# A change to a kernel

A Trainium2 kernel in raw Bass. Each change is traced through the code before it is run; then its result is given, and at the end why.

## The inputs

From the reference program:

~~~python
D_MODEL = 2048
BATCH = 1
SEQ = 256
DEPTH = 1
CHUNK = 64
N_MIXERS = 4
CONV_KERNEL = 31
LN_EPS = 1e-5
RWKV_HEAD_DIM = 64
RWKV_HEADS = D_MODEL // RWKV_HEAD_DIM
DECAY_LORA = 96
AAA_LORA = 96
GATE_LORA = 256
GN_EPS = 64e-5
SHORT_KERNEL = 3
FOX_HEAD_DIM = 128
FOX_HEADS = D_MODEL // FOX_HEAD_DIM
Q_BLOCK = 128
D_FF = 4 * D_MODEL
RMS_EPS = 1e-6
HEAD_DIM = 128
N_GDN_HEADS = 8
N_MOBA_HEADS = 8
GDN_WIDTH = N_GDN_HEADS * HEAD_DIM
MOBA_WIDTH = N_MOBA_HEADS * HEAD_DIM
MIX_WIDTH = GDN_WIDTH + MOBA_WIDTH
IN_PROJ_WIDTH = 4 * GDN_WIDTH + 2 * N_GDN_HEADS + 3 * MOBA_WIDTH
GDN_CONV = 4
GDN_CHUNK = 64
MOBA_BLOCK = 256
MOBA_TOPK = 3
MOBA_Q_CHUNK = 64
REL_BUCKETS = 32
REL_MAX_DIST = 128
MEM_LEN = 256
N_XATTN_HEADS = 4
XATTN_WIDTH = N_XATTN_HEADS * HEAD_DIM
D_FF_2 = 5632
FFN_CONV = 3
EPS = 1e-6
NEG = -1e30
_drawn_inputs = setup_inputs
def setup_inputs(seed=0):
    out = dict(first_inputs(seed))
    for name, value in second_inputs(seed + 1).items():
        if name != "x":
            out[name + "_2"] = value
    return out
def setup_inputs(seed=0):
    import zlib
    import numpy as np
    out = dict(_drawn_inputs(seed))
    spreads = {}
    factors = {'norm1_g': 3.925,
     'norm2_g': 2.963,
     'cc_b_in': 3.185,
     'cc_ln_g': 3.297,
     'cc_ln_b': 3.362,
     'mix_norm_g_2': 3.254,
     'gdn_norm_g_2': 8.0,
     'moba_norm_g_2': 4.376,
     'xattn_norm_g_2': 8.0,
     'mem_norm_g_2': 8.0,
     'ffn_norm_g_2': 12.363,
     'ffn_conv_b_2': 18.167,
     'final_norm_g_2': 7.895}
    for name, (base, spread) in spreads.items():
        noise = np.random.default_rng([zlib.crc32(name.encode()), seed]).standard_normal(out[name].shape)
        drawn = base * np.exp(spread * noise) if base else spread * noise
        out[name] = __import__('jax').numpy.asarray(drawn.astype(out[name].dtype))
    for name, factor in factors.items():
        out[name] = (out[name] * factor).astype(out[name].dtype)
    return out
~~~

## The kernel

This version passes the check below. Parts that the changes do not touch are left out, as marked.

~~~python
from contextlib import ExitStack
import numpy as np
import concourse.bass as bass
from concourse import mybir
F32 = mybir.dt.float32
F32R = mybir.dt.float32r
ALU = mybir.AluOpType
ACT = mybir.ActivationFunctionType
AX = mybir.AxisListType
P = 128
T = 256
TT = T // P
D = 2048
KT = D // P
COLS = 512
CT = COLS // P
PAIR = COLS // 2
PT = PAIR // P
SLOT_K = 2
DFF = 8192
MLP_CHUNK = 1024
DFF2 = 5632
CONV_K = 31
GDN_K = 4
FFN_K = 3
HD = 128
NG = 8
NM = 8
NX = 4
CHUNK = 64
NCH = T // CHUNK
GW = NG * HD
NEG = -1e30
RAW = 4
SPLIT = 4
BUCKETS = 32
TURN_AFTER = 7
N_MLP = DFF // MLP_CHUNK
N_FFN = DFF2 // COLS
def rel_buckets(distance):
    max_exact = BUCKETS // 2
    nf = np.maximum(distance, 1).astype(np.float32)
    large = max_exact + (np.log(nf / np.float32(max_exact)) / np.float32(np.log(128 / max_exact))
# ... lines 44 to 50 stand in the diff
    i, j = np.arange(P)[:, None], np.arange(P)[None, :]
# ... lines 52 to 57 stand in the diff
    }
    out = {k: v.astype(np.float32) for k, v in out.items()}
    out["causal_neg"] = np.where(same & (i >= j), 0, NEG).astype(np.float32)
    i, j = i[:BLOCK], j[:, :BLOCK]
    blocks = [i == j]
    for n in range(1, 6):
        m = ((i >> n) == (j >> n)) & (((i >> (n - 1)) & 1) == 1) & (((j >> (n - 1)) & 1) == 0)
        blocks += [m, m.T] if n == 1 else [m.T]
    blocks = np.concatenate(blocks + [np.zeros((BLOCK, BLOCK), bool)], axis=1).astype(np.float32)
    for n in range(2):
        out[f"blocks_{n + 1}"] = np.tile(blocks[:, n * P:(n + 1) * P], (P // BLOCK, 1))
    return np.stack([out[k] for k in MASKS], axis=1)
def bucket_rows():
    distance = 255 - np.arange(BIAS_W)
    hot = (rel_buckets(np.maximum(distance, 0))[None, :] == np.arange(BUCKETS)[:, None]).astype(np.float32)
    neg = np.where(distance >= 0, 0, NEG).astype(np.float32)
    return hot, np.broadcast_to(neg, (NM, BIAS_W)).copy()
VECTORS = [("norm1_g", 16), ("norm2_g", 16), ("cc_b_in", 32), ("cc_dw_b", 16), ("cc_ln_g", 16),
           ("cc_ln_b", 16), ("cc_b_out", 16), ("final_g", 16), ("mix_norm_g_2", 16), ("gdn_norm_g_2", 1),
           ("moba_norm_g_2", 1), ("xattn_norm_g_2", 16), ("mem_norm_g_2", 16), ("ffn_norm_g_2", 16),
           ("ffn_conv_b_2", 44), ("final_norm_g_2", 16)]
FILTERS = [("cc_dw", 16, CONV_K), ("gdn_conv_w_2", 24, GDN_K), ("ffn_conv_w_2", 44, FFN_K)]
def columns():
    at, n = {}, 0
    for name, tiles in VECTORS:
        at[name] = n
        n += tiles
    for name, tiles, taps in FILTERS:
        at[name] = n
        n += tiles * taps
    return at, n
COL, N_COLS = columns()
class Signal:
    def __init__(self, handle, step=1):
        self.handle, self.step, self.count, self.values, self.rehearsing = handle, step, 0, {}, True
    def mark(self, *key):
        self.count += self.step
        if key:
            self.values[key] = self.count
        return self.handle, self.step
    def note(self, *key):
        self.values[key] = self.count
    def at(self, *key):
        if self.rehearsing:
            return self.handle, self.values.get(key, 1)
        return self.handle, self.values[key]
    def last(self):
        return self.handle, self.count
class Ring:
    def __init__(self, buffers):
        self.buffers, self.n, self.holder, self.place, self.given = buffers, 0, {}, {}, {}
    def take(self, *key):
        i = self.n % len(self.buffers)
        self.n += 1
        before = self.holder.get(i)
        self.holder[i], self.place[key] = key, i
        return self.buffers[i], self.given.get(before, [])
    def at(self, *key):
        return self.buffers[self.place.get(key, 0)]
# ... lines 117 to 170 left out
EARLY = KT // SLOT_K * 2
WARM = 5
WIDE_K = SLOT_K * COLS // PAIR
class Kernel:
    def __init__(self, nc, stack, dram):
        self.nc, self.stack, self.dram = nc, stack, dram
        self.signals = []
        self.pe_done, self.act_done, self.dve_done, self.pool_done = (
            self.new_signal(n) for n in ("pe_done", "act_done", "dve_done", "pool_done"))
        self.w_landed = [self.new_signal(f"w_landed{i}", 16) for i in range(RAW)]
        self.x_landed = [self.new_signal(f"x_landed{n}", 16) for n in range(KT // PT)]
        self.mem_landed = [self.new_signal(f"mem_landed{g}", 16) for g in range(CT)]
        self.w_early = [self.new_signal(f"w_early{i}", 16) for i in range(SPLIT)]
        self.landed = {n: self.new_signal(f"{n}_landed", 16) for n in (
            "masks", "columns", "more masks", "filters", "one_hot", "bias_neg", "rel_bias", "w_ba", "heads", "bias")}
        self.bias_stored, self.x_stored = self.new_signal("bias_stored", 16), self.new_signal("x_stored", 16)
        self.buffers()
        self.plan()
        self.rings = [self.acc, self.bank, self.sq, self.tmp, self.gate, self.glu, self.ffn_pad, self.ffn_gate] = [
            Ring(b) for b in (self.acc_buf, self.bank_buf, self.sq_buf, self.tmp_buf, self.gate_buf, self.glu_buf,
                              self.ffn_pad_buf, self.ffn_gate_buf)]
        self.rewind()
    def new_signal(self, name, step=1):
        self.signals.append(Signal(self.stack.enter_context(self.nc.semaphore(name)), step))
        return self.signals[-1]
    def sbuf(self, name, shape, dt=F32, stack=None):
        return (stack or self.stack).enter_context(self.nc.sbuf_tensor(name, shape, dt))[:]
    def psum(self, name, shape):
        return self.stack.enter_context(self.nc.psum_tensor(name, shape, F32))[:]
    def col(self, name, i, n=1):
        return self.cols[:, COL[name] + i:COL[name] + i + n]
    def m(self, name):
        return self.mask[:, MASKS.index(name), :]
    def block_mask(self, name):
        n = BLOCK_MASKS.index(name)
        at = n * BLOCK % P
        return self.m(f"blocks_{n * BLOCK // P + 1}")[:, at:at + BLOCK]
    def buffers(self):
        self.x = self.sbuf("x_residual", [P, KT, T])
        with ExitStack() as early:
            self.normed = self.sbuf("h_plain", [P, KT, T], F32, early)
        self.h = side_by_side(self.sbuf("h_operand", [P, KT, 2, T], F32R))
        self.mem_k = self.sbuf("mem_k", [P, NX, T])
        self.mem_v = self.sbuf("mem_v", [P, TT, NX * HD])
        self.w_raw = [self.sbuf(f"w_raw{i}", [P, SLOT_K, COLS]) for i in range(RAW)]
        with ExitStack() as early:
            self.mem_in = self.sbuf("mem_in", [P, KT, T], F32, early)
        self.w_hi = [self.sbuf(f"w_hi{i}", [P, SLOT_K, COLS], F32R) for i in range(SPLIT)]
        with ExitStack() as early:
            self.w_first = [self.sbuf(f"w_first{i}", [P, SLOT_K, COLS], F32, early) for i in range(SPLIT)]
        self.w_lo = [self.sbuf(f"w_lo{i}", [P, SLOT_K, COLS], F32R) for i in range(SPLIT)]
        self.sq_buf = [self.sbuf("squares", [P, CT, T])]
        self.tmp_buf = [self.sbuf(f"scratch{i}", [P, CT, T]) for i in range(2)]
        self.square_sum = [b.rearrange("p k t -> p (k t)") for b in self.tmp_buf]
        rows = self.sbuf("rows", [P, 2, T])
        self.row = {norm: rows[:, i % 2, :] for i, norm in enumerate(NORMS)}
        self.double_gain = self.sbuf("double_gain", [P, KT])
        self.mask = self.sbuf("masks", [P, len(MASKS), P])
        self.cols = self.sbuf("feature_columns", [P, N_COLS])
        self.eps = self.sbuf("epsilons", [P, 3])
        self.acc_buf = [self.psum(f"product{i}", [P, 2 * 512]) for i in range(2)]
        self.bank_buf = [self.psum(f"small{i}", [P, 512]) for i in range(4)]
        with ExitStack() as first:
            sb = lambda name, shape, dt=F32: self.sbuf(name, shape, dt, first)
            with ExitStack() as early:
                self.mem_scaled, self.squares = (self.sbuf(n, [P, KT, T], F32, early) for n in ("mem_scaled", "first_squares"))
            with ExitStack() as early:
                self.sbuf("below_conv_hi", [P, KT, T], F32R, early)
                conv_hi = self.sbuf("conv_hi", [P, KT, T], F32R, early)
            hidden = sb("mlp_hidden", [P, KT, 2, T], F32R)
            self.u = sb("conv_out", [P, KT, T])
            self.gate_buf = [sb(f"gate{i}", [P, PT, T]) for i in range(2)]
            self.glu_buf = [sb(f"glu{i}", [P, PT, CONV_K - 1 + T]) for i in range(3)]
            self.mean, self.mem_col = sb("mean", [P, T]), sb("mem_column", [P, TT])
            self.conv_operand = Operand(conv_hi, sb("conv_lo", [P, KT, T], F32R))
        first, second = (b.rearrange("p k t -> p (k t)") for b in self.tmp_buf)
        self.hot, self.neg, self.rel = first[0:BUCKETS, 0:BIAS_W], second[0:NM, 0:BIAS_W], second[0:BUCKETS, COLS:COLS + NM]
        self.inputs = [self.sbuf(f"heads{g}", [P, 4, CT, T]) for g in range(2)]
# ... lines 249 to 256 stand in the diff
            self.moba_small, self.moba_root = sb("moba_small", [P, NM, 3, TT]), sb("moba_root", [P, NM, TT])
            self.v_own = sb("moba_v", [P, TT, NM * HD])
            below_mid = 2 * NG + 8 * TT * NG + 3 * 2 * TT * NG + 3 * TT * NG + TT * 2 * NG + TT + NM * 3 * TT + NM * TT + TT * NM * HD
            self.work = sb("delta_work", [P, 5, TT, CT, P])
            self.state, self.ends = sb("state", [P, CT, HD]), sb("last_decay", [P, TT, 2, NG])
            self.pad = sb("conv_pad", [P, CT, GDN_K - 1 + T])
# ... lines 263 to 268 stand in the diff
        by_token = lambda x: x.rearrange("p k t -> p (k t)").rearrange("p (t h n) -> p t h n", t=TT, h=CT)
        self.v_beta = self.o = [by_token(x[:, 3]) for x in self.inputs]
        self.z_tok = [by_token(z) for z in self.z]
        self.mq, self.mk = self.q_t, self.k_t
        self.decay, self.a, self.a_t, self.u_t, self.qk_t = ([self.work[:, n, t] for t in range(TT)] for n in range(5))
        flat = lambda n: self.work[:, n].rearrange("p t h n -> p (t h n)")
        by_block = lambda x: x.rearrange("p (s t h n) -> p s t h n", t=TT, h=CT, n=BLOCK)
        self.inv_u = by_block(flat(0)[:, 0:CT * P])
        self.y = by_block(flat(0)[:, CT * P:CT * P + CT * P // 2])
        self.sums_by_row = flat(1)[:, 0:2 * T]
        self.qk_squares = [flat(n).rearrange("p (h t) -> p h t", h=CT) for n in (1, 2)]
        off = self.sq_buf[0].rearrange("p k t -> p (k t)")
        self.a_blocks, self.off = by_block(off[:, 0:CT * P]), by_block(off[:, CT * P:CT * P + CT * P // 2])
        self.kb, self.kd = (by_token(b) for b in self.tmp_buf)
        self.bias_sb = self.work[:, 0:2].rearrange("p a t h n -> p (a t h n)").rearrange("p (h j) -> p h j", h=NM)
        self.moba_e = [flat(2), flat(3), flat(4)]
        self.cross_q = self.inputs[0][:, 0]
        self.cross_e = [x.rearrange("p k t -> p (k t)") for x in (*(self.inputs[1][:, 1 + i] for i in range(3)), self.inputs[0][:, 1])]
        self.cross_small = self.inputs[1][:, 0].rearrange("p k t -> p (k t)")[:, 0:NX * 3 * TT].rearrange(
            "p (h a t) -> p h a t", h=NX, a=3)
        self.cross_col = self.inputs[1][:, 0].rearrange("p k t -> p (k t)")[:, NX * 3 * TT:NX * 3 * TT + TT]
        spare = self.inputs[1].rearrange("p a k t -> p (a k t)")
        wide = FFN_K - 1 + T
        self.ffn_pad_buf = [spare[:, i * CT * wide:(i + 1) * CT * wide].rearrange("p (k t) -> p k t", k=CT) for i in range(2)]
        self.ffn_gate_buf = [self.inputs[0][:, 2 + i] for i in range(2)]
        ct = MLP_CHUNK // P
        self.mlp_mid = [side_by_side(hidden[:, i * ct:(i + 1) * ct]) for i in range(2)]
        self.ffn_mid = [side_by_side(self.mid.both[:, i * CT:(i + 1) * CT]) for i in range(FFN_MID)]
        self.w_raw_wide, self.w_hi_wide, self.w_lo_wide = (
            [w.rearrange("p k n -> p (k n)").rearrange("p (k n) -> p k n", n=PAIR) for w in ws] for ws in (self.w_raw, self.w_hi, self.w_lo))
    def rewind(self):
        for s in self.signals:
            s.count = 0
        for r in self.rings:
            r.n, r.holder = 0, {}
        self.pe_beside, self.act_beside, self.dve_beside, self.pool_beside = (Threads() for _ in range(4))
    def plan(self):
        d = self.dram
        self.parts, self.slots, self.on_pool, self.order = [], {}, [], {}
        def product(key, name, col, pool, k0=0, n=D):
            first = len(self.parts)
            for r in range(k0, k0 + n, SLOT_K * P):
                self.parts.append([d[name][r:r + SLOT_K * P, col:col + COLS].rearrange("(k p) n -> p k n", p=P)])
            self.slots[key] = range(first, len(self.parts))
            self.on_pool += [pool and i % pool == 0 for i in self.slots[key]]
        def wide(key, name, col, k0=0, n=D, in_turn=False):
            steps, rows = [], range(k0, k0 + n, WIDE_K * P)
            for s, half in [(s, half) for s in range(len(rows)) for half in range(2)] if in_turn else [
                    (s, half) for half in range(2) for s in range(len(rows))]:
                steps.append((half, s, len(self.parts)))
                c = col + half * PAIR
                self.parts.append([d[name][rows[s]:rows[s] + WIDE_K * P, c:c + PAIR].rearrange("(k p) n -> p k n", p=P)])
                self.on_pool.append(False)
            self.order[key] = [(half, s, i, s == len(rows) - 1) for half, s, i in steps]
        for b in range(D // PAIR):
            first = len(self.parts)
            for r in range(0, D, SLOT_K * P):
# ... lines 326 to 345 left out
        for b in MOBA_BLOCKS:
            product(("moba", b), "w_in_2", 4 * GW + 2 * NG + b * COLS, 0)
        for g in range(2):
            product(("w_in", 3, g), "w_in_2", 3 * GW + g * COLS, 0)
        for half, b in W_OUT_ORDER:
            product(("w_out", half, b), "w_out_2", b * COLS, 0, half * GW, GW)
        wide(("xq",), "w_xq_2", 0)
        for b, half in XO_ORDER:
# ... lines 354 to 473 left out
    for half, s, i, last in k.order[key]:
# ... lines 475 to 498 left out
    for half, s, i, last in k.order[key]:
# ... lines 500 to 504 left out
    for half, s, i, last in k.order[key]:
# ... lines 506 to 510 left out
    for half, s, i, last in k.order[key]:
# ... lines 512 to 593 left out
def pe_total(k, pe, norm):
# ... lines 595 to 598 left out
    pe.matmul(bank[:, 0:T], k.m("ones"), k.square_sum[0][:, 0:T], start=True, stop=True).then_inc(*k.pe_done.mark("total", norm))
def act_row(k, act, norm, row_free):
# ... lines 601 to 603 left out
    act.activation(k.row[norm], k.bank.at("total", norm)[:, 0:T], ACT.Sqrt, bias=k.eps[:, 0:1], scale=1.0 / D).then_inc(
# ... lines 605 to 612 left out
        done = dve.scalar_tensor_tensor(out=out[:, t, :], in0=src[:, t, :], scalar=k.col(gain, g * CT + t), in1=k.row[norm],
                                        op0=ALU.mult, op1=ALU.mult)
# ... lines 615 to 634 left out
def dve_residual(k, dve, key, b, acc, before, bias=None):
# ... lines 636 to 641 left out
        done = dve.tensor_tensor(x, x, y, ALU.add)
# ... lines 643 to 651 left out
def act_prepare(k, act, norm, b, x, target_free, made, gain, half=None):
# ... lines 653 to 656 left out
        done = act.activation(x.hi[:, n, :], k.x[:, n, :], ACT.Copy, scale=gain_column(k, gain, n))
    done.then_inc(*k.act_done.mark("hi", norm, b, half))
    k.act_done.note("hi", norm, b)
def dve_prepare(k, dve, norm, b, gain, x, half=None):
    dve.wait_ge(*k.act_done.at("hi", norm, b, half))
    for n in tiles_of(b, half):
        done = dve.scalar_tensor_tensor(out=x.lo[:, n, :], in0=k.x[:, n, :], scalar=gain_column(k, gain, n),
                                        in1=x.hi[:, n, :].bitcast(F32), op0=ALU.mult, op1=ALU.subtract)
# ... lines 665 to 696 left out
def pool_conformer(k, pool):
    for i, v in enumerate([1e-6, 1e-5, 128e-6]):
        pool.memset(k.eps[:, i:i + 1], v).then_inc(*k.pool_done.mark("eps"))
    for buf in k.glu_buf:
        pool.memset(buf[:, :, 0:CONV_K - 1], 0.0).then_inc(*k.pool_done.mark("glu padded"))
def pe_sum_of_squares(k, pe, norm, n_before):
# ... lines 703 to 708 left out
    pe.matmul(bank[:, 0:T], k.m("ones"), k.squares[:, 0, :], start=True, stop=True).then_inc(*k.pe_done.mark("total", norm))
# ... lines 710 to 720 left out
def pe_conformer(k, pe):
# ... lines 722 to 725 left out
    def mem_column():
# ... lines 727 to 731 left out
        for t in range(TT):
            done = pe.transpose(bank[:, cut(t)], k.row["mem_norm"][:, cut(t)], k.m("identity"))
        done.then_inc(*k.pe_done.mark("mem column"))
        yield
    def bias_rows():
# ... lines 737 to 743 left out
        pe.matmul(bank[0:NM, 0:BIAS_W], k.rel, k.hot, start=True, stop=True).then_inc(*k.pe_done.mark("bias rows"))
        yield
    def add_to_mean(b):
# ... lines 747 to 749 left out
        for n in range(CT):
            t, rows = b * PT + n, slice(n * STRIP, (n + 1) * STRIP)
            done = pe.matmul(bank[rows, 0:T], k.m("ones")[:, 0:STRIP], k.u[:, t, :], start=b == 0, stop=b == D // PAIR - 2)
        if b == D // PAIR - 2:
            done.then_inc(*k.pe_done.mark("strips of mean"))
# ... lines 755 to 768 left out
    def sums_of_layer_norm():
# ... lines 770 to 774 left out
        for t in range(PT):
            done = pe.matmul(bank[:, 0:T], k.m("ones"), k.squares[:, t, :], start=t == 0, stop=t == PT - 1)
# ... lines 777 to 785 left out
    def mean():
        pe.wait_ge(*k.act_done.at("strips of mean"))
        pe.matmul(k.bank.at("mean")[:, T:2 * T], k.m("ones"), k.mean, start=True, stop=True).then_inc(*k.pe_done.mark("mean"))
# ... lines 789 to 795 left out
def act_conformer(k, act):
    d = k.dram
    act.dma_start(k.cols[:, 0:COL["cc_dw"]], d["feature_columns"][:, 0:COL["cc_dw"]]).then_inc(*k.landed["columns"].mark(0))
    act.wait_ge(*k.pool_done.at("eps"))
    act.activation(k.mem_col[:, 0:1], k.eps[:, 0:1], ACT.Sqrt).then_inc(*k.act_done.mark())
# ... lines 801 to 809 left out
    def root(norm):
        act.wait_ge(*k.pe_done.at("total", norm))
        act.activation(k.row[norm], k.bank.at("total", norm)[:, 0:T], ACT.Sqrt, bias=k.eps[:, 0:1], scale=1.0 / D).then_inc(
# ... lines 813 to 856 left out
    for b in range(D // PAIR):
# ... lines 858 to 863 left out
        if b == 6:
            act.wait_ge(*k.bias_stored.at("one row"))
            act.dma_start(d["bias_rows"][:, 1:, :], d["bias_rows"][:, 0:1, :].broadcast_to([NM, P - 1, BIAS_W])).then_inc(
# ... lines 867 to 878 left out
    act.wait_ge(*k.pe_done.at("strips of mean"))
    act.activation(k.mean, k.bank.at("mean")[:, 0:T], ACT.Copy).then_inc(*k.act_done.mark("strips of mean"))
# ... lines 881 to 888 left out
    act.activation(k.row["layer_norm"], k.bank.at("variance")[:, 0:T], ACT.Sqrt, bias=k.eps[:, 1:2], scale=1.0 / D).then_inc(
# ... lines 890 to 910 left out
def dve_conformer(k, dve):
# ... lines 912 to 925 left out
    def bias_rows():
        dve.wait_ge(*k.pe_done.at("bias rows"))
        dve.wait_ge(*k.landed["bias_neg"].at(0))
        dve.tensor_tensor(k.neg, k.neg, k.bank.at("bias rows")[0:NM, 0:BIAS_W], ALU.add).then_inc(*k.dve_done.mark("bias rows"))
# ... lines 930 to 1043 left out
        before = [k.act_done.at("squares", "norm1", b), k.x_landed[PT * b].at(0), k.x_landed[PT * b + 1].at(0)]
# ... lines 1045 to 1121 left out
        before = [k.dve_done.at("added", "w2", c - 1, b, half)] if c else [k.act_done.at("squares", "norm2", b)]
# ... lines 1123 to 1138 left out
def pe_two_norms(k, pe):
# ... lines 1140 to 1142 left out
    for n, name in enumerate(("mix_norm", "final1")):
        pe.wait_ge(*k.dve_done.at("sums", name))
        done = pe.matmul(bank[:, n * T:(n + 1) * T], k.m("ones"), k.square_sum[n][:, 0:T], start=True, stop=True)
    done.then_inc(*k.pe_done.mark("total", "mix_norm"))
    yield
def act_two_norms(k, act):
# ... lines 1149 to 1151 left out
    act.activation(r1, k.bank.at("total", "mix_norm")[:, 0:T], ACT.Sqrt, bias=k.eps[:, 0:1], scale=1.0 / D).then_inc(
        *k.act_done.mark("root", "final1"))
    act.wait_ge(*k.dve_done.at("mean of scaled squares"))
    act.activation(r2, r2, ACT.Sqrt, bias=k.eps[:, 0:1], scale=1.0 / D).then_inc(*k.act_done.mark("root", "mix_norm"))
    yield
def dve_two_norms(k, dve):
# ... lines 1158 to 1163 left out
    dve.tensor_tensor(r2, r2, r1, ALU.mult).then_inc(*k.dve_done.mark("mean of scaled squares"))
# ... lines 1165 to 1176 left out
def pe_gates(k, pe):
    n = 2 * NG
# ... lines 1179 to 1184 left out
    for t in range(TT):
        done = pe.transpose(bank[:, cut(t)], k.row["mix_norm"][:, cut(t)], k.m("identity"))
# ... lines 1187 to 1206 left out
    for t in range(TT):
        done = pe.transpose(bank[:, t * n:(t + 1) * n], k.ba_rows[:, cut(t)], k.m("identity")[0:n, 0:n])
# ... lines 1209 to 1213 left out
    bank, free = k.bank.take("sums of g")
# ... lines 1215 to 1217 left out
    for t in range(TT):
        pe.matmul(bank[:, t * NG:(t + 1) * NG], k.m("cumsum"), k.g[:, t, :], start=True, stop=True)
        pe.matmul(bank[:, (TT + t) * NG:(TT + t + 1) * NG], k.m("same_chunk"), k.g[:, t, :], start=True, stop=True)
    ends, free = k.bank.take("ends of odd chunks")
    for f in free:
        pe.wait_ge(*f)
    for odd, at in ((0, bank[:, NCH * NG:]), (1, ends)):
        r = half_of(odd)
        for t in range(TT):
            done = pe.matmul(at[:, t * NG:(t + 1) * NG], k.m("ones")[r], k.g[r, t, :], start=True, stop=True)
    done.then_inc(*k.pe_done.mark("sums of g"))
    yield
def act_gates(k, act):
    n = 2 * NG
# ... lines 1232 to 1255 left out
    act.activation(k.beta, k.ba[:, :, 0:NG], ACT.Exp, scale=-1.0).then_inc(*k.act_done.mark("beta exp"))
# ... lines 1257 to 1262 left out
    act.activation(ab, ab, ACT.Ln, bias=k.m("ones")[:, 0:1]).then_inc(*k.act_done.mark("softplus log"))
# ... lines 1264 to 1266 left out
    act.wait_ge(*k.pe_done.at("sums of g"))
    act.wait_ge(*k.dve_done.at("cum"))
    for odd, src in ((0, k.bank.at("sums of g")[:, NCH * NG:]), (1, k.bank.at("ends of odd chunks"))):
        act.activation(k.ends[:, :, odd, :], src[:, 0:TT * NG].rearrange("p (t n) -> p t n", t=TT), ACT.Exp).then_inc(
            *k.act_done.mark("ends"))
    k.bank.give(("ends of odd chunks",), k.act_done)
    act.wait_ge(*k.dve_done.at("k_decay log"))
    act.activation(k.k_decay, k.k_decay, ACT.Exp).then_inc(*k.act_done.mark("k_decay"))
    act.activation(k.grown, k.cum, ACT.Exp).then_inc(*k.act_done.mark("gates"))
    yield
def dve_gates(k, dve):
    n = 2 * NG
# ... lines 1279 to 1283 left out
    wide = lambda v: v.unsqueeze(1).broadcast_to([P, TT, NG])
# ... lines 1285 to 1287 left out
    dve.tensor_tensor(e, k.ba[:, :, NG:2 * NG], wide(k.dt_bias), ALU.add).then_inc(*k.dve_done.mark("a plus bias"))
    dve.wait_ge(*k.act_done.at("beta exp"))
    dve.tensor_scalar(k.beta, k.beta, 1.0, None, ALU.add).then_inc(*k.dve_done.mark())
    dve.wait_ge(*k.dve_done.last())
    dve.reciprocal(k.beta, k.beta).then_inc(*k.dve_done.mark("beta"))
    dve.wait_ge(*k.act_done.at("softplus log"))
# ... lines 1294 to 1301 left out
    bank = k.bank.at("sums of g")
    upto = bank[:, 0:TT * NG].rearrange("p (t n) -> p t n", t=TT)
    whole = bank[:, TT * NG:2 * TT * NG].rearrange("p (t n) -> p t n", t=TT)
    dve.wait_ge(*k.pe_done.at("sums of g"))
    dve.tensor_copy(k.cum, upto).then_inc(*k.dve_done.mark("cum"))
    dve.wait_ge(*k.act_done.at("ends"))
    dve.wait_ge(*k.dve_done.last())
    dve.tensor_tensor(k.k_decay, whole, k.cum, ALU.subtract).then_inc(*k.dve_done.mark("k_decay log"))
    k.bank.give(("sums of g",), k.dve_done)
# ... lines 1311 to 1322 left out
def pe_delta(k, pe, g):
# ... lines 1324 to 1335 left out
    bank = open_bank("sums of squares", g)
    for n, name in enumerate("qk"):
        pe.wait_ge(*k.act_done.at("squares", name, g))
        for h in heads:
            done = pe.matmul(bank[h * STRIP:(h + 1) * STRIP, n * T:(n + 1) * T], k.m("ones")[:, 0:STRIP], k.qk_squares[n][:, h, :],
                             start=True, stop=True)
    done.then_inc(*k.pe_done.mark("sums of squares", g))
    yield
    bank = open_bank("sums turned", g)
    pe.wait_ge(*k.act_done.at("rows of sums", g))
    for n in range(2 * TT):
        done = pe.transpose(bank[:, cut(n)], k.sums_by_row[:, cut(n)], k.m("identity"))
    done.then_inc(*k.pe_done.mark("sums turned", g))
    yield
    for t in range(TT):
        bank = open_bank("rows", g, t)
        pe.wait_ge(*k.dve_done.at("logs by column", g, t))
        for r in HALVES:
            done = pe.matmul(by_head(bank)[r, :, r], k.m("ones")[r, 0:CHUNK], k.u_t[t][r, :, r], start=True, stop=True)
# ... lines 1355 to 1367 left out
    for t in range(TT):
        if t:
# ... lines 1370 to 1372 left out
            for j, h, r in in_blocks:
                done = pe.matmul(bank[r, 0, j, h, :], k.a[j][r, h, r], k.m("identity")[r, r], start=True, stop=True)
            done.then_inc(*k.pe_done.mark("a turned", g))
            bank = by_block(open_bank("a across", g))
            for j, h, first, second in in_pairs:
                done = pe.matmul(bank[first, 1, j, h, :], k.a[j][second, h, first], k.m("identity")[second, second], start=True,
# ... lines 1379 to 1382 left out
        for h in heads:
            done = pe.transpose(bank[:, cut(h)], k.qk_t[t][:, h, :], k.m("identity"))
        done.then_inc(*k.pe_done.mark("qk turned", g, t))
        yield
    for t in range(TT):
        bank = open_bank("k turned", g, t)
        for h in heads:
            done = pe.transpose(bank[:, cut(h)], kt[:, h, cut(t)], k.m("identity"))
# ... lines 1391 to 1446 left out
            last_carried, last_read = a, b
        if carry:
            last_carried.then_inc(*k.pe_done.mark("carried", g, carry))
        if read:
            last_read.then_inc(*k.pe_done.mark("inter", g, read))
    def grown(c):
        t, r = c // TT, half_of(c)
        bank = open_bank("grown", g, c)
        if c:
            pe.wait_ge(*k.dve_done.at("v new", g, c))
        else:
            pe.wait_ge(*k.act_done.at("v", g, t))
        pe.wait_ge(*k.act_done.at("kd", g, t))
        for h in heads:
            done = pe.matmul(bank[:, cut(h)], k.kd[r, t, h, :], k.a[t][r, h, :], start=True, stop=True)
        done.then_inc(*k.pe_done.mark("grown", g, c))
    def intra(t):
        bank = open_bank("intra", g, t)
        pe.wait_ge(*k.dve_done.at("v new", g, 2 * t + 1))
        pe.wait_ge(*k.act_done.at("qk turned", g, t))
        for h in heads:
            done = pe.matmul(bank[:, cut(h)], k.qk_t[t][:, h, :], k.a[t][:, h, :], start=True, stop=True)
        done.then_inc(*k.pe_done.mark("intra", g, t))
    grown(0)
    yield
    from_state(1, None)
    yield
    grown(1)
    intra(0)
    yield
    from_state(2, 1)
    yield
    grown(2)
    yield
    from_state(3, 2)
    from_state(None, 3)
    yield
    intra(1)
    yield
    yield from idle(3)
def act_delta(k, act, g):
    heads = range(CT)
    hs = slice(g * CT, (g + 1) * CT)
    if g:
        act.wait_ge(*k.pe_done.at("intra", 0, 1))
        act.wait_ge(*k.dve_done.at("normed o", 0))
    for n, (name, x) in enumerate((("q", k.q_t[g]), ("k", k.k_t[g]))):
        act.wait_ge(*k.act_done.at("silu", g, n))
        act.activation(k.qk_squares[n], x, ACT.Square).then_inc(*k.act_done.mark("squares", name, g))
    yield
    act.wait_ge(*k.pe_done.at("sums of squares", g))
    act.activation(k.sums_by_row, k.bank.at("sums of squares", g), ACT.Copy).then_inc(*k.act_done.mark("rows of sums", g))
    k.bank.give(("sums of squares", g), k.act_done)
    act.wait_ge(*k.dve_done.at("g"))
    for t in range(TT):
        for h in heads:
# ... lines 1503 to 1508 stand in the diff
    act.wait_ge(*k.pe_done.at("sums turned", g))
    act.activation(k.logs[:, 0, :, hs], logs[0], ACT.Ln, bias=k.eps[:, 2:3], scale=float(HD)).then_inc(*k.act_done.mark())
    act.activation(k.logs[:, 1, :, hs], logs[1], ACT.Ln, bias=k.eps[:, 0:1]).then_inc(*k.act_done.mark("logs", g))
    k.bank.give(("sums turned", g), k.act_done)
    act.wait_ge(*k.act_done.last())
    act.activation(k.unit[:, :, :, hs], k.logs[:, :, :, hs], ACT.Exp, scale=-0.5).then_inc(*k.act_done.mark("unit", g))
    yield
    for t in range(TT):
        d = k.decay[t]
        act.wait_ge(*k.dve_done.at("decay log", g, t))
        for h in heads:
            act.activation(d[:, h, :], d[:, h, :], ACT.Exp, bias=k.cum[:, t, g * CT + h:g * CT + h + 1]).then_inc(
                *k.act_done.mark("decay", g, t))
    yield
    yield
    yield
    for t in range(TT):
        if t:
            act.wait_ge(*k.pe_done.at("a turned", g))
            act.activation(k.a_blocks[:, 0], by_block(k.bank.at("a turned", g))[:, 0], ACT.Copy).then_inc(
                *k.act_done.mark("a turned", g))
            k.bank.give(("a turned", g), k.act_done)
            act.wait_ge(*k.pe_done.at("a across", g))
            act.activation(k.a_blocks[:, 1], by_block(k.bank.at("a across", g))[:, 1], ACT.Copy).then_inc(
                *k.act_done.mark("a across", g))
            k.bank.give(("a across", g), k.act_done)
        act.wait_ge(*k.pe_done.at("qk turned", g, t))
        act.activation(k.qk_t[t], by_head(k.bank.at("qk turned", g, t)), ACT.Copy).then_inc(*k.act_done.mark("qk turned", g, t))
        k.bank.give(("qk turned", g, t), k.act_done)
        yield
    for t in range(TT):
        bank = k.bank.at("k turned", g, t)
        act.wait_ge(*k.pe_done.at("k turned", g, t))
        act.wait_ge(*k.dve_done.at("factors", g))
        for h in heads:
            c = g * CT + h
            act.activation(k.kb[:, t, h, :], bank[:, cut(h)], ACT.Copy, scale=k.beta_decay[:, t, c:c + 1]).then_inc(
                *k.act_done.mark("kb", g, t))
        for h in heads:
            c = g * CT + h
            act.activation(k.kd[:, t, h, :], bank[:, cut(h)], ACT.Copy, scale=k.k_decay[:, t, c:c + 1]).then_inc(
                *k.act_done.mark("kd", g, t))
        k.bank.give(("k turned", g, t), k.act_done)
    yield
    for n in LEVELS:
        act.wait_ge(*k.pe_done.at("y", g, n))
        if n > 2:
            act.wait_ge(*k.pe_done.at("step", g, n - 1))
        act.activation(k.y, by_block(k.bank.at("y", g, n))[:, 0:1], ACT.Copy).then_inc(*k.act_done.mark("y", g, n))
        k.bank.give(("y", g, n), k.act_done)
        yield
        yield
    for t in range(TT):
        act.wait_ge(*k.pe_done.at("v", g, t))
        act.activation(k.a[t], by_head(k.bank.at("v", g, t)), ACT.Copy).then_inc(*k.act_done.mark("v", g, t))
        k.bank.give(("v", g, t), k.act_done)
        act.wait_ge(*k.pe_done.at("w", g, t))
        act.activation(k.a_t[t], by_head(k.bank.at("w", g, t)), ACT.Copy).then_inc(*k.act_done.mark("w", g, t))
        k.bank.give(("w", g, t), k.act_done)
    yield
    def inter(t):
        bank, rows = k.bank.at("inter", g, t), slice(0, P) if t else slice(CHUNK, P)
        act.wait_ge(*k.pe_done.at("inter", g, 2 * t + 1))
        for h in heads:
            c = g * CT + h
            act.activation(k.o[g][rows, t, h, :], bank[rows, cut(h)], ACT.Copy, scale=k.grown[rows, t, c:c + 1]).then_inc(
                *k.act_done.mark("inter", g, t))
        k.bank.give(("inter", g, t), k.act_done)
    yield
    yield
    yield
    inter(0)
    yield
    yield
    inter(1)
    yield
    yield
    for t in range(TT):
        act.wait_ge(*k.dve_done.at("o", g, t))
        for h in heads:
            c = g * CT + h
            act.activation(k.decay[t][:, h, :], k.o[g][:, t, h, :], ACT.Square, accum_out=k.o_small[:, 0, t, c:c + 1]).then_inc(
                *k.act_done.mark("o squares", g))
    yield
    root = k.o_small[:, 0, :, hs]
    act.wait_ge(*k.dve_done.at("o sums", g))
    act.activation(root, root, ACT.Ln, bias=k.eps[:, 0:1], scale=1.0 / HD).then_inc(*k.act_done.mark())
    act.wait_ge(*k.act_done.last())
    act.activation(root, root, ACT.Exp, scale=-0.5).then_inc(*k.act_done.mark("o roots", g))
    yield
    yield
def dve_delta(k, dve, g):
    heads = range(CT)
    hs = slice(g * CT, (g + 1) * CT)
    yield
# ... lines 1604 to 1618 stand in the diff
    dve.tensor_tensor(k.beta_unit[:, :, hs], k.beta[:, :, hs], unit_k, ALU.mult).then_inc(*k.dve_done.mark("beta unit", g))
    dve.tensor_tensor(k.k_decay[:, :, hs], k.k_decay[:, :, hs], unit_k, ALU.mult).then_inc(*k.dve_done.mark())
    dve.wait_ge(*k.dve_done.at("beta unit", g))
    dve.tensor_tensor(k.beta_decay[:, :, hs], k.beta_unit[:, :, hs], k.grown[:, :, hs], ALU.mult).then_inc(
        *k.dve_done.mark("factors", g))
    yield
    for t in range(TT):
        dve.wait_ge(*k.pe_done.at("rows", g, t))
        dve.tensor_tensor(k.decay[t], four(k.m("causal_neg")), by_head(k.bank.at("rows", g, t)), ALU.subtract).then_inc(
            *k.dve_done.mark("decay log", g, t))
        k.bank.give(("rows", g, t), k.dve_done)
    yield
    for t in range(TT):
        bank = k.bank.at("kk", g, t)
        dve.wait_ge(*k.pe_done.at("kk", g, t))
        dve.wait_ge(*k.pe_done.at("sums turned", g))
        dve.wait_ge(*k.act_done.at("decay", g, t))
        for h in heads:
            c = g * CT + h
            done = dve.scalar_tensor_tensor(out=k.a[t][:, h, :], in0=bank[:, cut(h)], scalar=k.beta_unit[:, t, c:c + 1],
                                            in1=k.decay[t][:, h, :], op0=ALU.mult, op1=ALU.mult)
        done.then_inc(*k.dve_done.mark("a", g, t))
        k.bank.give(("kk", g, t), k.dve_done)
        dve.wait_ge(*k.pe_done.at("qk", g, t))
        dve.tensor_tensor(k.qk_t[t], by_head(k.bank.at("qk", g, t)), k.decay[t], ALU.mult).then_inc(*k.dve_done.mark("qk", g, t))
        k.bank.give(("qk", g, t), k.dve_done)
        yield
    inv, u = (k.inv_u[:, n] for n in range(2))
    flat = lambda x: x.rearrange("p t h n -> p (t h) n")
    a, u_full = k.work[:, 1], k.work[:, 3]
    dve.wait_ge(*k.dve_done.at("qk", g, 1))
    for r in BLOCKS:
        mask = k.block_mask("merge1")[r].unsqueeze(1).unsqueeze(1).broadcast_to([BLOCK, TT, CT, BLOCK])
        dve.tensor_tensor(inv[r], a[r, :, :, r], mask, ALU.mult).then_inc(*k.dve_done.mark("one below", "inv", g))
    yield
    yield
    dve.wait_ge(*k.act_done.at("a turned", g))
    dve.tensor_tensor(flat(u), flat(k.a_blocks[:, 0]), in_all(k.block_mask("merge1_t"), TT * CT), ALU.mult).then_inc(
        *k.dve_done.mark("one below", "u", g))
    dve.wait_ge(*k.dve_done.at("one below", "u", g))
    both = k.inv_u.rearrange("p s t h n -> p (s t h) n")
    dve.scalar_tensor_tensor(out=both, in0=both, scalar=-1.0, in1=in_all(k.block_mask("identity"), 2 * TT * CT), op0=ALU.mult,
                             op1=ALU.add).then_inc(*k.dve_done.mark("u", g, 1))
    k.dve_done.note("inv", g, 1)
    yield
    for n in LEVELS:
        yield
        bank = by_block(k.bank.at("step", g, n))
        dve.wait_ge(*k.pe_done.at("step", g, n))
        dve.wait_ge(*k.dve_done.at("u", g, n - 1))
        if n < 5:
            dve.tensor_tensor(k.inv_u, k.inv_u, bank, ALU.subtract).then_inc(*k.dve_done.mark("u", g, n))
            k.dve_done.note("inv", g, n)
        elif n == 5:
            dve.tensor_tensor(inv, inv, bank[:, 0], ALU.subtract).then_inc(*k.dve_done.mark("inv", g, n))
            dve.wait_ge(*k.pool_done.at("u zeros", g))
# ... lines 1675 to 1690 left out
    def grow(c):
        t, bank = c // TT, k.bank.at("grown", g, c)
        dve.wait_ge(*k.pe_done.at("grown", g, c))
# ... lines 1694 to 1702 left out
        k.bank.give(("grown", g, c), k.dve_done)
# ... lines 1704 to 1729 left out
    total, twice = k.o_small[:, 0, :, hs], k.o_small[:, 1, :, hs]
# ... lines 1731 to 1738 left out
    for t in range(TT):
        factor = k.o_small[:, 0, t, hs].unsqueeze(2).broadcast_to([P, CT, HD])
        done = dve.tensor_tensor(k.o[g][:, t], k.o[g][:, t], factor, ALU.mult)
# ... lines 1742 to 1760 left out
def pe_turn(k, pe, name, g, src, ready):
    for half in range(2):
# ... lines 1763 to 1766 left out
        for n in range(CT):
            h, t = half * 2 + n // TT, n % TT
            done = pe.transpose(bank[:, cut(n)], src(t, h), k.m("identity"))
        done.then_inc(*k.pe_done.mark(name, g, half))
def act_turned(k, act, name, g, out, gain):
    for half in range(2):
# ... lines 1773 to 1776 left out
def pe_moba(k, pe, h):
    g, own = h // CT, slice(h * HD, (h + 1) * HD)
# ... lines 1779 to 1790 left out
        done = pe.matmul(bank[:, t * P:t * P + (t + 1) * P], q[:, cut(t)], keys[:, 0:(t + 1) * P], start=True, stop=True)
# ... lines 1792 to 1797 left out
    for i, (t, n, at) in enumerate(blocks):
        done = pe.transpose(bank[:, cut(i)], e[:, at:at + P], k.m("identity"))
# ... lines 1800 to 1804 left out
    for i, (t, n, at) in enumerate(blocks):
        done = pe.matmul(bank[:, cut(t)], p_t[:, cut(i)], k.v_own[:, n, own], start=n == 0, stop=n == t)
# ... lines 1807 to 1831 left out
def dve_moba(k, dve, h):
# ... lines 1833 to 1840 left out
    for t in range(TT):
        seg = slice(t * P, t * P + (t + 1) * P)
        dve.scalar_tensor_tensor(out=e[:, seg], in0=src[:, seg], scalar=HD ** -0.5, in1=bias[:, (1 - t) * P:T], op0=ALU.mult,
# ... lines 1844 to 1860 left out
def act_moba_norm(k, act, g):
    root = k.moba_root[:, g * CT:(g + 1) * CT, :]
    act.wait_ge(*k.dve_done.at("moba sums", g))
    act.activation(root, root, ACT.Ln, scale=1.0 / HD).then_inc(*k.act_done.mark())
# ... lines 1865 to 1872 left out
def dve_moba_norm(k, dve, g):
    hs = slice(g * CT, (g + 1) * CT)
    root, total, squares = k.moba_root[:, hs, :], k.moba_small[:, hs, 1, :], k.moba_small[:, hs, 2, :]
# ... lines 1876 to 1878 left out
    dve.scalar_tensor_tensor(out=root, in0=root, scalar=HD * 1e-6, in1=squares, op0=ALU.mult, op1=ALU.add).then_inc(
# ... lines 1880 to 1882 left out
    factor = root.rearrange("p h t -> p (h t)").unsqueeze(2).broadcast_to([P, CT * TT, HD])
# ... lines 1884 to 1902 left out
def side_work(delta, head, norm):
# ... lines 1904 to 1915 left out
    yield from counted(in_turn([head(h) for h in range(CT, NM)], 3, norm(1)))
def pe_mixer(k, pe):
    def turn_v(g):
        yield from idle(TURN_AFTER - 1)
        for t in range(TT):
# ... lines 1921 to 1924 left out
            for h in range(CT):
                done = pe.transpose(bank[:, cut(h)], k.z[g][:, h, cut(t)], k.m("identity"))
# ... lines 1927 to 1950 left out
    for n, (half, b) in enumerate(W_OUT_ORDER):
        pe_product(k, pe, ("w_out", half, b), k.mid, heads_ready, k_tiles=range(half * KT // 2, (half + 1) * KT // 2),
                   held=("mixer", b), opening=half == 1, closing=half == 0)
def act_mixer(k, act):
    d = k.dram
    def start():
        act.wait_ge(*k.pe_done.at("w2", N_MLP - 1, CT - 1))
        act.wait_ge(*k.dve_done.at("mlp over"))
        act.dma_start(k.w_ba.rearrange("p (k n) -> p k n", k=KT),
                      d["w_in_2"][:, 4 * GW:4 * GW + 2 * NG].rearrange("(k p) n -> p k n", p=P)).then_inc(*k.landed["w_ba"].mark(0))
# ... lines 1961 to 1967 left out
    def turn_v(g):
        for t in range(TT):
            act.wait_ge(*k.pe_done.at("v turned", g, t))
            act.wait_ge(*k.dve_done.at("beta"))
            for h in range(CT):
                c = g * CT + h
                act.activation(k.v_beta[g][:, t, h, :], k.bank.at("v turned", g, t)[:, cut(h)], ACT.Copy,
                               scale=k.beta[:, t, c:c + 1]).then_inc(*k.act_done.mark("v turned", g))
# ... lines 1976 to 1986 left out
        psum, half = k.acc.at(("moba", b)), k.v_own[:, :, (b - 4) * COLS:(b - 3) * COLS]
# ... lines 1988 to 1993 left out
    def delta(g):
        yield from act_delta(k, act, g)
        if g:
# ... lines 1997 to 1999 left out
            skew = bass.AP(d["bias_rows"].tensor, P - 1, [[BIAS_W - 1, P], [P * BIAS_W, NM], [1, T]])
# ... lines 2001 to 2023 left out
    for half, b in W_OUT_ORDER:
        act_product(k, act, ("w_out", half, b),
                    None if half else (lambda: act_next(k, act, "xattn_norm", b, k.h, ("w_in", 3, 1), ("w_out", 0, b), "xattn_norm_g_2")))
def dve_mixer(k, dve):
# ... lines 2028 to 2031 left out
    def taps(g, part, out):
        for j in range(GDN_K):
            for t in range(CT):
                w = k.col("gdn_conv_w_2", (part * NG + g * CT + t) * GDN_K + j)
# ... lines 2036 to 2086 left out
    for half, b in W_OUT_ORDER:
        dve_product(k, dve, ("w_out", half, b), None if half else (lambda: add(b)))
def pool_mixer(k, pool):
    pool_wide_product(k, pool, ("w2", N_MLP - 1, CT - 1))
    def zeros():
# ... lines 2092 to 2095 left out
        for w in (k.w_ba_hi, k.w_ba_lo):
            pool.memset(w[:, KT * 2 * NG:].bitcast(F32), 0.0).then_inc(*k.pool_done.mark("w_ba padded"))
# ... lines 2098 to 2107 left out
def pe_cross(k, pe):
# ... lines 2109 to 2119 left out
    def turned(h):
        bank = open_bank("cross", "turned", h)
        pe.wait_ge(*k.dve_done.at("cross", "shares", h))
        for n in range(TT):
            for t in range(TT):
                i, at = n * TT + t, t * T + n * P
                done = pe.transpose(bank[:, cut(i)], k.cross_e[h][:, at:at + P], k.m("identity"))
        done.then_inc(*k.pe_done.mark("cross", "turned", h))
    def out(h):
# ... lines 2129 to 2131 left out
        for n in range(TT):
            done = pe.matmul(bank[:, 0:T], k.mem_v[:, n, h * HD:(h + 1) * HD], k.cross_e[h][:, 512 + n * T:512 + (n + 1) * T],
                             start=n == 0, stop=n == TT - 1)
        done.then_inc(*k.pe_done.mark("cross", "out", h))
    def first_heads():
# ... lines 2137 to 2142 left out
        for t in range(TT):
            done = pe.transpose(bank[:, cut(t)], k.row["xattn_norm"][:, cut(t)], k.m("identity"))
# ... lines 2145 to 2156 left out
    for n, (b, half) in enumerate(XO_ORDER):
# ... lines 2158 to 2165 left out
def act_cross(k, act):
# ... lines 2167 to 2187 left out
    def first_heads():
        yield from idle(4)
        act.activation(k.token_col[:, 0:1], k.eps[:, 0:1], ACT.Exp).then_inc(*k.act_done.mark())
        act.wait_ge(*k.pe_done.at("cross column"))
        columns = k.bank.at("cross column")[:, 0:T].rearrange("p (t n) -> p t n", t=TT)[:, :, 0]
        act.activation(k.cross_col, columns, ACT.Copy, scale=HD ** -0.5).then_inc(*k.act_done.mark("cross column"))
# ... lines 2194 to 2202 left out
    for half, s, i, last in k.order["xq",]:
# ... lines 2204 to 2215 left out
    for n, (b, half) in enumerate(XO_ORDER):
# ... lines 2217 to 2271 left out
    for half, s, i, last in k.order["xq",]:
# ... lines 2273 to 2286 left out
    for n, (b, half) in enumerate(XO_ORDER):
# ... lines 2288 to 2298 left out
def pe_ffn(k, pe):
# ... lines 2300 to 2315 left out
    pe.matmul(bank[:, 0:T], k.m("ones"), k.square_sum[0][:, 0:T], start=True, stop=False, skip_group_check=True)
    for t in range(CT):
        if t % PT == 0:
            pe.wait_ge(*k.act_done.at("squares", "final2", CT - 1, t // PT))
        done = pe.matmul(bank[:, 0:T], k.m("ones"), k.tmp_buf[1][:, t, :], start=False, stop=t == CT - 1, skip_group_check=True)
    done.then_inc(*k.pe_done.mark("total", "final2"))
def act_ffn(k, act):
# ... lines 2323 to 2363 left out
        for half in range(2):
            gained(b, tiles_of(b, half))
        yield
    def over(p, b, half):
# ... lines 2368 to 2371 left out
        if b == 0 and half == 0:
            act.activation(k.token_col[:, 0:1], k.eps[:, 0:1], ACT.Sqrt).then_inc(*k.act_done.mark())
# ... lines 2374 to 2427 left out
        before = [k.dve_done.at("added", "ffn_down", p - 1, b, half)] if p else [k.act_done.at("squares", "ffn_norm", b)]
# ... lines 2429 to 2461 left out
        for half in range(2):
# ... lines 2463 to 2540 left out
def kernel(**inputs):
# ... lines 2542 to 2549 left out
    dram["bias_rows"] = nc.dram_tensor("bias_rows", [NM, P, BIAS_W], F32, kind="Internal").ap()
# ... lines 2551 to 2553 left out
~~~

## The check

Each version is built for the chip and then run in the instruction-level simulator with its race detector on. The run must end, and the outputs must be finite and agree with the reference within bounds. A version can fail by a data race, a semaphore race, a deadlock, NaN or inf, wrong values, a read of memory that it has not written, or a refusal by the build. The simulator fills memory that was never written with NaN and refuses most reads of bytes that still belong to an earlier tile.

## Change 1, to the kernel above

~~~diff
--- before.py
+++ after.py
@@ -44,7 +44,7 @@
                          * np.float32(BUCKETS - max_exact)).astype(np.int32)
     return np.where(distance < max_exact, distance, np.minimum(large, BUCKETS - 1))
 BLOCK = 32
-MASKS = ["identity", "ones", "cumsum", "same_chunk", "causal_neg", "blocks_1", "blocks_2"]
+MASKS = ["identity", "ones", "cumsum", "same_chunk", "causal_neg", "blocks_1", "blocks_2", "half_identity"]
 BLOCK_MASKS = ["identity", "merge1"] + [f"merge{n}_t" for n in range(1, 6)]
 BIAS_W = 384
 def masks():
@@ -52,6 +52,7 @@
     same = (i // CHUNK) == (j // CHUNK)
     out = {
         "identity": i == j,
+        "half_identity": (i == j) * 0.5,
         "ones": np.ones((P, P), bool),
         "cumsum": same & (i <= j),
         "same_chunk": same,
@@ -249,8 +250,8 @@
         with ExitStack() as second:
             sb = lambda name, shape, dt=F32: self.sbuf(name, shape, dt, second)
             self.dt_bias, self.a_log = sb("dt_bias", [P, NG]), sb("a_log", [P, NG])
-            self.beta, self.g, self.cum, self.grown, self.k_decay, self.beta_unit, self.beta_decay, self.half_log = (
-                sb(n, [P, TT, NG]) for n in ("beta", "log_decay", "cum", "grown", "k_decay", "beta_unit", "beta_decay", "half_log"))
+            self.beta, self.g, self.cum, self.grown, self.k_decay, self.beta_unit, self.beta_decay = (
+                sb(n, [P, TT, NG]) for n in ("beta", "log_decay", "cum", "grown", "k_decay", "beta_unit", "beta_decay"))
             self.logs, self.unit, self.o_small = (sb(n, [P, 2, TT, NG]) for n in ("logs", "unit", "o_small"))
             self.small = sb("gate_small", [P, 3, TT, NG])
             self.ba, self.token_col = sb("ba", [P, TT, 2 * NG]), sb("token_column", [P, TT])
@@ -263,6 +264,7 @@
             self.ba_rows = sb("ba_rows", [2 * NG, T])
             self.w_ba = sb("w_ba", [P, KT * 2 * NG])
             self.w_ba_hi, self.w_ba_lo = (sb(n, [P, KT * 2 * NG + P - 2 * NG], F32R) for n in ("w_ba_hi", "w_ba_lo"))
+        self.idle_log = self.sbuf("idle_log", [P, 1])
         self.sbuf("below_mid", [P, below_mid + TT * CT * P])
         self.mid = side_by_side(self.sbuf("mid_operand", [P, KT, 2, T], F32R))
         self.q_t, self.k_t, self.z = ([x[:, n] for x in self.inputs] for n in range(3))
@@ -1503,6 +1505,7 @@
             c = g * CT + h
             act.activation(k.u_t[t][:, h, :], k.m("cumsum"), ACT.Copy, scale=k.g[:, t, c:c + 1]).then_inc(
                 *k.act_done.mark("g by column", g, t))
+    act.activation(k.idle_log, k.eps[:, 2:3], ACT.Ln).then_inc(*k.act_done.mark("table of logarithms", g))
     yield
     bank = k.bank.at("sums turned", g).rearrange("p (n t h r) -> p n t h r", n=2, t=TT, h=CT)
     logs = [bank[:, n, :, :, 0] for n in range(2)]
@@ -1604,15 +1607,13 @@
     yield
     dve.wait_ge(*k.act_done.at("gates"))
     dve.wait_ge(*k.act_done.at("logs", g))
-    dve.tensor_scalar(k.half_log[:, :, hs], k.logs[:, 1, :, hs], 0.5, None, ALU.mult).then_inc(*k.dve_done.mark("half log", g))
     unit_q, unit_k = k.unit[:, 0, :, hs], k.unit[:, 1, :, hs]
-    dve.wait_ge(*k.dve_done.at("half log", g))
     for t in range(TT):
         dve.wait_ge(*k.act_done.at("g by column", g, t))
         for h in heads:
             c = g * CT + h
             u = k.u_t[t][:, h, :]
-            done = dve.scalar_tensor_tensor(out=u, in0=k.m("identity"), scalar=k.half_log[:, t, c:c + 1], in1=u, op0=ALU.mult,
+            done = dve.scalar_tensor_tensor(out=u, in0=k.m("half_identity"), scalar=k.logs[:, 1, t, c:c + 1], in1=u, op0=ALU.mult,
                                             op1=ALU.add)
         done.then_inc(*k.dve_done.mark("logs by column", g, t))
     dve.wait_ge(*k.act_done.at("unit", g))
~~~

### Trace

1. The hunks in order.
- `MASKS` gains "half_identity" as an eighth entry, so `self.mask` goes from [128, 7, 128] to [128, 8, 128].
- `masks()` gains `(i == j) * 0.5`.
- `half_log` leaves the `second` stack, and seven gate tiles remain.
- `idle_log` [128, 1] is allocated after `second` closes, before `below_mid`.
- `act_delta` gains one `Ln` into `idle_log`, marked "table of logarithms".
- `dve_delta` loses the `tensor_scalar` into `half_log` and its wait. The scalar becomes `k.logs[:, 1, t, c:c + 1]` and in0 becomes `k.m("half_identity")`.

2. Mask values. `(i == j) * 0.5` is [128, 128] float64, and `out = {k: v.astype(np.float32) ...}` turns it into float32. It is built before `i, j` are cut to BLOCK. The stack goes by name, so identity to blocks_2 keep indices 0 to 6 and half_identity is 7. `block_mask` looks up "blocks_1" and "blocks_2" by name and is not displaced.

3. Who writes `mask[:, 7, :]` in SBUF? The signals are "masks" and "more masks", and both DMAs are in lines left out, as is the shape of the DRAM input. What the printed lines show is the position of the read. Before the new operand is read, DVE waits for "gates", "logs" and "g by column" of ACT. The ACT copy under "g by column" reads `k.m("cumsum")`, index 2, and PE used cumsum and same_chunk for "sums of g". DVE reads `causal_neg`, index 4, a few instructions later with only a PE wait. A second load that runs to the end of the stack would therefore already be ordered before this point. A load with hard-coded bounds would leave NaN at index 7. The deciding lines are left out, and this stays as residual risk.

4. Arithmetic. Before: identity * (0.5 * log) + u. After: (0.5 * identity) * log + u. Multiplication by 0.5 is exact, so the diagonal is the same and off the diagonal 0 * log is 0 for finite logs. The logs are `Ln(128 * sum + 128e-6)` and `Ln(sum + 1e-6)`, both finite for sums of squares. For g=0, t=0, h=0 the column is c=0; for g=1, t=1, h=3 it is c=7, inside `logs` [128, 2, 2, 8]. Index 1 on the second axis is the k half that `half_log` read.

5. Does the removed wait take an ordering with it? `half_log` was DVE to DVE and needed "half log". The new scalar comes from ACT under `mark("logs", g)`, and DVE still has `dve.wait_ge(*k.act_done.at("logs", g))`. The Trainium skill's VectorE page warns that a [P,1] statistic just written by the same engine is read stale without a semaphore; here the producer is another engine and is waited on. No printed line still waits for "half log". ACT later only reads `logs` for "unit", and g=1 writes other columns.

6. Operand legality. `scalar_tensor_tensor` has in0 [128,128] SBUF, in1 = u [128,128] SBUF written in place, and a pointer scalar in SBUF. All start at partition 0, so the quadrant rule for two SBUF inputs holds.

7. What lies under `idle_log`? The `second` stack has closed, so the tile takes its base: it shares the first 4 bytes with `dt_bias[:, 0]`. Is `dt_bias` still needed when ACT writes it? DVE reads it in "a plus bias", and g is computed from that sum. ACT writes `idle_log` after `act.wait_ge(*k.dve_done.at("g"))`, which is later on DVE's in-order count. The read is finished, and no printed line reads `dt_bias` again. The load of `dt_bias` was itself necessary for that read. In the first phase this address belongs to `conv_out` (offset 32768 from the base, after `mlp_hidden`), long over by then. The overlap is real but harmless.

8. The second write, for g=1, meets the first from g=0 on the same engine. ACT first passes `act.wait_ge(*k.pe_done.at("intra", 0, 1))`. PE reached that mark only after waits on ACT marks such as "v" and "kd" of g=0, whose counts are above the `Ln`. The two writes are ordered. The input `k.eps[:, 2:3]` is 128e-6, written by Pool and waited for at the start of `act_conformer`; Ln gives about -9, finite.

9. The mark adds one to `act_done` per g. It is made in both the rehearsal and the real pass, so all recorded values shift together. No yield is added, so the threads keep step.

10. Does `mid` still fit over `second`? `below_mid` still counts `8 * TT * NG`, one tile more than now exists. That is 64 bytes, and `idle_log` with its padding adds 32. Formerly `mid` began exactly at `work[:, 1]`; now it begins 96 bytes inside it. `work[:, 0]` is still clear of it. Mid tiles 8 to 15 formerly began at `state` and now begin 96 bytes into it, further from `work[:, 4]`, which MoBA heads use as `moba_e`. The other side: mid tile 7 now covers the first 96 bytes of `state`, and tile 3 runs 96 bytes into `work[:, 3]`. Are those live then? Tile 7 belongs to the second GDN group's output, turned after its recurrence, when `state` has no reader. Tiles 0 to 3 already lay over `work[:, 1]` and `work[:, 2]`, which are bias and `moba_e`, so their writer must come after the heads, which use `work[:, 3]` in the same rotation. The exact waits are in lines left out. At the far end, `second` beyond `work[:, 0]` is 16384 + 2048 + 128 + 4144 + 1024 + 1024 + 1472 + 1472 = 27696 bytes, below the 32768 of `mid`, so nothing lies past it.

11. Space in bytes per partition. x 16384, h 32768, mem_k and mem_v 8192, w_raw, w_hi and w_lo 49152, squares and scratch 12288, rows 2048, double_gain 64: 120896. Masks 4096, columns 994 * 4 = 3976, eps 12: 128980. The first phase adds 77528, giving 206508. The later one adds heads 32768, idle_log 4, below_mid 3458 * 4 = 13832 and mid 32768, giving 208352. The Trainium skill's SBUF page leaves 224 - 16, about 208 KiB. The margin is about 4,480 bytes, enough even for small padding per tensor.

12. Weighing. No printed line gives a fault. The riskiest new access is the DVE read of `mask[:, 7, :]`; what orders it is the wait on "g by column" behind masks already loaded, with the extent of the load itself unseen. Next is `idle_log` over `dt_bias`, closed by the wait for "g", then the 96-byte slide of `mid`. The forecast is that the version passes.

Verdict before the run: it passes the check (chance of passing: 86 in 100).

### Result

The version failed with a data race.

~~~text
RaceCondition: Single-core race (core 0)
WRITE(mid_operand) without proper synchronization with prior op READ(delta_work) which is PE instruction #9075, but this WRITE is only synchronized with PE instructions through #9074.
Prior Instruction I-10529 :  PE Matmult wait:S[act_done]>=845 out=[dt.float32@small3_set:[[512, 128], [1, 128]]] in=[dt.float32@masks_set:[[1024, 128], [1, 128]], dt.float32@delta_work_set+3072:[[5120, 128], [1, 128]]] start_tensor_calc=True stop_tensor_calc=True is_transpose=True tile_size=(128, 128) tile_position=(0, 0) 
Current Instruction I-23549 : DVE TensorTensor wait:S[act_done]>=848 out=[dt.float32r@mid_operand_set+256:[[8192, 128], [512, 4], [1, 256]]] in=[dt.float32@heads0_set+2048:[[4096, 128], [1, 1024]], dt.float32@mid_operand_set:[[8192, 128], [512, 4], [1, 256]]] op=AluOpType.subtract  update:S[dve_done]++1
~~~

## Trying a fix

DVE's write of `mid_operand`, tiles 0 to 3, low parts, is ordered only after PE #9074, while PE #9075 transposes `delta_work+3072`, the first 128 columns of `work[:, 3]`. Step 10 saw this overlap but trusted the waits; its 96-byte sum holds. Removing `half_log` moves `work` down 16 floats, `below_mid` still counts `8 * TT * NG`, and `idle_log` in front, with its padding, adds 8 floats. So `mid` starts 24 floats inside `work[:, 1]`, and the write at 256 with four steps of 512 ends 24 floats inside `work[:, 3]`, likely a MoBA head's `moba_e`. A repair must put `mid` back exactly at `work[:, 1]`: count seven tiles and allocate `idle_log` behind `mid`. That also frees `dt_bias` of the overlap; another wait would leave the misplaced layout.

~~~diff
--- before.py
+++ after.py
@@ -258,5 +258,5 @@
             self.moba_small, self.moba_root = sb("moba_small", [P, NM, 3, TT]), sb("moba_root", [P, NM, TT])
             self.v_own = sb("moba_v", [P, TT, NM * HD])
-            below_mid = 2 * NG + 8 * TT * NG + 3 * 2 * TT * NG + 3 * TT * NG + TT * 2 * NG + TT + NM * 3 * TT + NM * TT + TT * NM * HD
+            below_mid = 2 * NG + 7 * TT * NG + 3 * 2 * TT * NG + 3 * TT * NG + TT * 2 * NG + TT + NM * 3 * TT + NM * TT + TT * NM * HD
             self.work = sb("delta_work", [P, 5, TT, CT, P])
             self.state, self.ends = sb("state", [P, CT, HD]), sb("last_decay", [P, TT, 2, NG])
@@ -265,7 +265,7 @@
             self.w_ba = sb("w_ba", [P, KT * 2 * NG])
             self.w_ba_hi, self.w_ba_lo = (sb(n, [P, KT * 2 * NG + P - 2 * NG], F32R) for n in ("w_ba_hi", "w_ba_lo"))
-        self.idle_log = self.sbuf("idle_log", [P, 1])
         self.sbuf("below_mid", [P, below_mid + TT * CT * P])
         self.mid = side_by_side(self.sbuf("mid_operand", [P, KT, 2, T], F32R))
+        self.idle_log = self.sbuf("idle_log", [P, 1])
         self.q_t, self.k_t, self.z = ([x[:, n] for x in self.inputs] for n in range(3))
         by_token = lambda x: x.rearrange("p k t -> p (k t)").rearrange("p (t h n) -> p t h n", t=TT, h=CT)
~~~

`mid` starts at `work[:, 1]` again, so tiles 0 to 3 end where `work[:, 3]` begins and later tiles regain their old borders with `state`. `idle_log` now lies 79328 bytes above the base of the heads, beyond the first phase's 77528 plus padding and beyond `second`, so it shares bytes with nothing. The total falls to 208288 bytes, within about 208 KiB. What remains is a fault hidden behind this one, such as the extent of the mask load; that weighs little. Chance of passing: 92 in 100.

The patched version passed the check.

The pass confirms the layout repair: `mid` fits the planes from `work[:, 1]` again and the race is gone, with no wait added; the patched version was not run on a chip. The patch cures the fault and gives up no part of the change, since both `Ln` instructions into `idle_log` stay. The move of `idle_log` and the count of seven were run only together, so neither is proven alone. The try's "must" is too strict: a wait that puts this write after the last use, read or write, of the reached bytes of `work[:, 3]` would also order it, though the other shifted borders would then need the same check. The lines that hold the write and its waits are left out, and so is the choice of `moba_e` for each head, so the name given to the reader stays an inference; the two accesses themselves are in the message.

## Why change 1 failed

The deciding rule is in the message: a write must be ordered after earlier reads of its bytes. In the first kernel the exact fit protected these lines, since it kept tiles 0 to 3 inside `work[:, 1]` and `work[:, 2]`. The overview page of the Trainium skill calls unsynchronised access by two engines a real hazard, so a chip could transpose overwritten values (not run).

The trace in hindsight. Step 10 went wrong after finding the right bytes. It closed the question with "so their writer must come after the heads, which use `work[:, 3]` in the same rotation". Ordering after the users of `work[:, 1]` and `work[:, 2]` was taken to cover `work[:, 3]` too, with no printed line behind it.

The printed `self.moba_e = [flat(2), flat(3), flat(4)]` makes these separate buffers, and a writer that fitted exactly over planes 1 and 2 had no need to wait for the last reader of plane 3. Step 12 then ranked the slide third, behind the mask read and `idle_log`, and no run reported a fault on either of those. The space sums in step 11 recount correctly, with the padding between tensors left aside.

To carry over. When a tile is added or removed under a hand-counted overlay such as `below_mid`, recompute the overlay's start, and treat the bytes it newly reaches as unordered until the order after their earlier uses is found, whether by a direct wait or through a later event that is itself ordered after those uses.
